# A change to a kernel

A Trainium2 kernel in raw Bass. Each change is traced through the code before it is run; then its result is given, and at the end why.

## The inputs

From the reference program:

~~~python
D_MODEL = 1024
BATCH = 1
SEQ = 256
DEPTH = 2
EPS = 1e-6
PLE_DIM = 256
N_BRANCHES = 4
CONV_CH = 512
CONV_K = 31
SSM_HEADS = 8
SSM_HEAD_DIM = 64
SSM_INNER = SSM_HEADS * SSM_HEAD_DIM
SSM_GROUPS = 2
SSM_STATE = 64
SSM_CONV = 5
SSM_CONV_CH = SSM_INNER + 2 * SSM_GROUPS * SSM_STATE
SSM_CHUNK = 128
ATT_PATTERNS = ((128, 1), (512, 4), (2048, 16))
ATT_GROUPS = len(ATT_PATTERNS)
ATT_HEADS = 8
ATT_HEAD_DIM = 64
ATT_WIDTH = ATT_HEADS * ATT_HEAD_DIM
REL_BUCKETS = 32
REL_MAX_DIST = 1024
FNET_GROUPS = 4
FNET_GROUP_DIM = 128
FNET_WIDTH = FNET_GROUPS * FNET_GROUP_DIM
FFN_DIM = 2816
N_EXPERTS = 8
TOP_K = 2
EXPERT_DIM = 3584
ATT_IN_COLS = 3 * ATT_GROUPS * ATT_WIDTH
CONV_IN_COLS = 2 * CONV_CH
SSM_IN_COLS = SSM_INNER + SSM_CONV_CH + 2 * SSM_HEADS
FNET_IN_COLS = FNET_WIDTH
OFF_CONV = ATT_IN_COLS
OFF_SSM = OFF_CONV + CONV_IN_COLS
OFF_FNET = OFF_SSM + SSM_IN_COLS
IN_COLS = OFF_FNET + FNET_IN_COLS
kernel_name = 'hybrid_parallel_mixer_encoder'
~~~

The reference program's inputs, by name, type and shape:

~~~text
x: float32 [1, 256, 1024]
p: float32 [2, 1, 256, 256]
rel_bias: float32 [32, 24]
norm_mix: float32 [2, 1024]
w_in: float32 [2, 1024, 7440]
conv_dw: float32 [2, 31, 512]
conv_dw_b: float32 [2, 512]
conv_ln_g: float32 [2, 512]
conv_ln_b: float32 [2, 512]
conv_out: float32 [2, 512, 1024]
ssm_conv_w: float32 [2, 5, 768]
ssm_conv_b: float32 [2, 768]
ssm_a_log: float32 [2, 2, 8]
ssm_dt_bias: float32 [2, 2, 8]
ssm_d: float32 [2, 8]
ssm_norm: float32 [2, 512]
ssm_out: float32 [2, 512, 1024]
attn_out: float32 [2, 512, 1024]
fnet_out: float32 [2, 512, 1024]
w_gate: float32 [2, 4, 1024, 1024]
b_gate: float32 [2, 4, 1024]
w_out: float32 [2, 1024, 1024]
norm_ffn: float32 [2, 1024]
ffn_w1: float32 [1, 1024, 2816]
ffn_w3: float32 [1, 1024, 2816]
ffn_w2: float32 [1, 2816, 1024]
moe_router: float32 [1, 1024, 8]
moe_w1: float32 [1, 8, 1024, 3584]
moe_w3: float32 [1, 8, 1024, 3584]
moe_w2: float32 [1, 8, 3584, 1024]
ple_gate: float32 [2, 1024, 1024]
ple_proj: float32 [2, 256, 1024]
final_norm: float32 [1024]
~~~

## The kernel

This version passes the check below. Parts that the changes do not touch are left out, as marked.

~~~python
from contextlib import ExitStack
import math
import numpy as np
import concourse.bass as bass
from concourse import mybir
F32 = mybir.dt.float32
F32R = mybir.dt.float32r
I32 = mybir.dt.int32
U32 = mybir.dt.uint32
ACT = mybir.ActivationFunctionType
ALU = mybir.AluOpType
AX_X = mybir.AxisListType.X
P = 128
D_MODEL = 1024
SEQ = 256
DEPTH = 2
EPS = 1e-6
PLE_DIM = 256
N_BRANCHES = 4
CONV_CH, CONV_K = 512, 31
SSM_HEADS, SSM_HEAD_DIM, SSM_GROUPS, SSM_STATE, SSM_CONV = 8, 64, 2, 64, 5
SSM_INNER = SSM_HEADS * SSM_HEAD_DIM
SSM_CONV_CH = SSM_INNER + 2 * SSM_GROUPS * SSM_STATE
ATT_PATTERNS = ((128, 1), (512, 4), (2048, 16))
ATT_GROUPS, ATT_HEADS, ATT_HEAD_DIM = 3, 8, 64
# ... lines 26 to 31 left out
OFF_SSM = OFF_CONV + 2 * CONV_CH
OFF_DT = OFF_SSM + SSM_INNER + SSM_CONV_CH
OFF_FNET = OFF_DT + 2 * SSM_HEADS
MASKED = -1e30
KT = D_MODEL // P
TT = SEQ // P
CT = CONV_CH // P
XT = SSM_CONV_CH // P
DT = 2 * SSM_HEADS
# ... lines 41 to 45 left out
COLS = BLK // KT
# ... lines 47 to 49 left out
MIX_ROUNDS = 10
DENSE_CHUNKS = FFN_DIM // COLS
EXP_CHUNKS = EXPERT_DIM // COLS
DENSE_ROUNDS = (3 * DENSE_CHUNKS + RING - 1) // RING
PASS_ROUNDS = 3 * EXP_CHUNKS // RING
PLE_BLOCKS = 5
LAYER0_ROUNDS = MIX_ROUNDS + DENSE_ROUNDS + 1
UNIT = BLK // 2
# ... lines 58 to 71 left out
AT = {}
PK = 0
for _name, _n in _PARAMS:
    AT[_name] = PK
# ... lines 76 to 84 left out
FNET, CONV, SSM, ATT = range(4)
BRANCH_OF = (3, 1, 2, 0)
N_PROJ = 59
DTC = 20
SSM_HC = 7
SSM_YC = 6
RC_EXP, RC_MASK = 6, 13
T_XBC, T_Z, T_DT, T_FN, T_V = 8, 14, 18, 19, 23
T_Q = T_V + 12
HB = N_BRANCHES // 2
LATE_BLOCKS = HB * BRANCH_BLOCKS + 4
# ... lines 96 to 101 stand in the diff
    ctx = ExitStack()
    with ctx:
        def sb(name, shape, dt=F32):
            return ctx.enter_context(nc.sbuf_tensor(name, shape, dt))
        def sem(name):
            return ctx.enter_context(nc.semaphore(name))
        scratch = nc.dram_tensor("bias_rows", [ATT_HEADS, ATT_GROUPS, 2 * SEQ], F32)
# ... lines 109 to 113 left out
        mix = sb("mix", [P, KT, SEQ])
        pk = sb("params_sb", [P, PK])
        cst = sb("constants_sb", [P, CK])
        gs = sb("gs", [P, 2, SEQ])
        gt = sb("gt", [P, 2, SEQ])
        xbcp = sb("xbcp", [P, XT, SEQ + 2 * SPAD])
        glu = sb("glu", [P, CT, SEQ + 2 * PAD])
        topi = sb("topi", [P, TT, 8], U32)
        cnt = sb("cnt", [P, 4])
# ... lines 123 to 128 stand in the diff
        glu_a = msb("glu_a", [P, 2, 2, SEQ])
        glu_s = msb("glu_s", [P, 2, 2, SEQ])
        qk = msb("qk", [P, 2 * ATT_GROUPS, HP, SEQ])
        cvfa = msb("cvfa", [P, 2 * CT * SEQ])
        v = msb("v", [P, TT, ATT_GROUPS * ATT_WIDTH])
        ex = msb("ex", [P, 2, 6, P])
        mm_ = msb("mm", [P, 2, 6, P])
        sc = msb("sc", [P, SSM_GROUPS, 6, P])
        ua = msb("ua", [P, 2, 4, P])
        dts = msb("dts", [P, 8, TT * DT])
        dt_ = msb("dt", [P, TT, DT])
# ... lines 140 to 147 left out
        ybr = msb("ybr", [P, N_BRANCHES * CT, SEQ])
# ... lines 149 to 153 left out
        cv = view(cvfa[:, :], 0, [CT, SEQ], "p (c t) -> p c t", c=CT)
        fa = view(cvfa[:, :], CT * SEQ, [2, TT, 2 * P], "p (a t c) -> p a t c", a=2, t=TT)
        cvx = view(glu_a[:, :, :, :], 0, [CT, SEQ], "p (c t) -> p c t", c=CT)
        ys = view(glu_s[:, :, :, :], 0, [TT, SSM_INNER], "p (t c) -> p t c", t=TT)
# ... lines 158 to 160 left out
        xs = view(ybr[:, :, :], 3 * CT * SEQ, [TT, SSM_INNER], "p (t c) -> p t c", t=TT)
        bias = [bias0, view(cvfa[:, :], 0, [TT, GK], "p (t k) -> p t k", t=TT)]
# ... lines 163 to 191 left out
        ps = ctx.enter_context(nc.psum_tensor("ps", [P, 8 * 512], F32))
        def bank(b, lo=0, n=512):
            return ps[:, 512 * b + lo:512 * b + lo + n]
        def par(name, i=0, n=1):
            return pk[:, AT[name] + i:AT[name] + i + n]
        def con(name, i=0, n=P):
            return cst[:, CAT[name] + i:CAT[name] + i + n]
# ... lines 199 to 208 left out
        s_hr = sem("h_tile_ready")
# ... lines 210 to 215 left out
        s_pj = sem("proj_tile_ready")
        s_pf = sem("proj_tile_copied")
        s_glu = sem("glu_ready")
        s_cvw = sem("conv_chain")
# ... lines 220 to 223 left out
        s_lns = sem("ln_sum_ready")
        s_lnc = sem("ln_chain")
# ... lines 226 to 231 left out
        s_xtc = sem("x_transposed_copied")
        s_bc = sem("bc_scores_ready")
        s_sc = sem("bc_scores_masked")
        s_ua = sem("dta_rows_ready")
        s_r = sem("cumsum_ready")
        s_hc = sem("ssm_head_chain")
        s_ex = sem("decay_ready")
        s_mm = sem("ssm_mix_ready")
        s_y = sem("ssm_y_ready")
        s_yh = sem("ssm_head_y_done")
        s_yc = sem("ssm_y_chain")
        s_ya = sem("ssm_sd_ready")
        s_yt = sem("ssm_y_transposed")
        s_ybs = sem("ssm_branch_ready")
# ... lines 246 to 260 left out
        s_sg = sem("gate_ready")
        s_bt = sem("gated_tile")
        s_mz = sem("mix_zeroed")
# ... lines 264 to 302 left out
        s_pg = sem("ple_gate_ready")
        s_pt = sem("ple_term_ready")
        s_out = sem("out_written")
        s_step = sem("pool_step")
        def wait_block(eng, r, j):
            eng.wait_ge(s_loaded[j % RING], (r + (j // RING + 1)) * 16)
# ... lines 309 to 335 left out
        def _(sp):
# ... lines 337 to 339 left out
            sp.dma_start(pk[:, :], pk_in[0]).then_inc(s_pk, 16)
# ... lines 341 to 395 left out
        def _(pe):
            def chain(dst, lhs, rhs):
                for k, (a, b) in enumerate(zip(lhs, rhs)):
                    m = pe.matmul(dst, a, b, start=k == 0, stop=k == len(lhs) - 1)
                return m
# ... lines 401 to 406 left out
            def project(l):
                base = l * N_PROJ
                def room(t):
                    if t >= 4:
                        pe.wait_ge(s_pf, base + (t - 3))
# ... lines 412 to 415 left out
                def product(dst, j, operands, first):
                    for k in range(KT):
                        if first and k % 4 == 0:
                            pe.wait_ge(s_ed, l * (2 * EARLY_BLOCKS) + (2 * j + k // 4 + 1))
# ... lines 420 to 422 left out
                    m.then_inc(s_pj, 1)
# ... lines 424 to 447 left out
                m.then_inc(s_pj, 1)
# ... lines 449 to 451 left out
                    t += 2
                assert t == T_V
                for j in range(11, 17):
# ... lines 455 to 465 stand in the diff
                pe.wait_ge(s_pf, l * N_PROJ + T_Q)
                for g in range(FNET_GROUPS):
                    if g >= 2:
                        pe.wait_ge(s_f1c, l * FNET_GROUPS + (g - 1))
                    for tt in range(TT):
                        m = pe.matmul(bank(4 + g % 2, tt * 2 * P, 2 * P), fu[:, g, tt * P:tt * P + P],
                                      con("dft_ch", 0, 2 * P), start=True, stop=True)
# ... lines 473 to 476 left out
            def fnet_tokens(l, g):
# ... lines 478 to 480 left out
                lhs = [fa[:, g % 2, tt, part * P:part * P + P] for part in range(2) for tt in range(TT)]
                rhs = [con(name, tt * SEQ, SEQ) for name in ("dft_cos", "dft_sin") for tt in range(TT)]
                chain(bank(6 if g % 2 == 0 else 3, 0, SEQ), lhs, rhs).then_inc(s_f2, 1)
            def conv_norm(l, second):
                if second:
# ... lines 486 to 492 stand in the diff
                for tt in range(TT):
                    for c in range(CT):
                        m = pe.transpose(bank(4 + tt, c * P, P), xbc[:, c, tt * P:tt * P + P], con("ident"))
                    m.then_inc(s_xt, 1)
# ... lines 497 to 537 stand in the diff
                r = l * LAYER0_ROUNDS + b
                out_j = PROJ_BLOCKS + 3 * (m_ // 4) + 1
                j = out_j + (1 if m_ % 4 >= 2 else -1)
# ... lines 541 to 544 left out
                pe.wait_ge(s_bm, l * (N_BRANCHES * KT) + b * KT + (m_ + 1))
# ... lines 546 to 549 left out
                chain(bank(6 + m_ % 2, SEQ, SEQ), tile_w(j, m_ % 2), [xn[:, k, :] for k in range(KT)]).then_inc(s_br, 1)
            def pair(l, i, half):
                n = l * UNITS + i * 8 + 4 * half
                pe.wait_ge(s_qkp, l * (2 * HP) + i * 4 + (2 * half + 2))
                def scores(u):
                    lo = 64 * (u // TT)
                    if u:
                        pe.wait_ge(s_sb, n + u)
                    for g in range(ATT_GROUPS):
                        m = pe.matmul(bank(4, g * SEQ, SEQ),
                                      qkp[lo:lo + 64, 0, g, (u % TT) * P:(u % TT) * P + P],
                                      qkp[lo:lo + 64, 1, g, :], start=True, stop=True)
# ... lines 562 to 567 stand in the diff
                        m = pe.transpose(bank(2 * (u % 2), b * P, P), sa[:, u % 2, b * P:b * P + P], con("ident"))
                    m.then_inc(s_t, 1)
                def values(u):
                    pe.wait_ge(s_tc, n + (u + 1))
                    chain(bank(2 * (u % 2), GK, 64), [pt[:, u % 2, b * P:b * P + P] for b in range(6)],
                          [v[:, b % 2, bass.ds(i * (2 * P) + (half * P + b // 2 * ATT_WIDTH + 64 * (u // TT)), 64)]
# ... lines 574 to 587 left out
                transposes(2)
                tile(3)
                transposes(3)
# ... lines 591 to 598 stand in the diff
                        pair(l, i, half)
                pe.wait_ge(s_oc, l * UNITS + UNITS)
                for c in range(CT):
                    for tt in range(TT):
                        m = pe.transpose(bank(c // 2, (c % 2) * SEQ + tt * P, P), ao[:, tt, c * P:c * P + P],
                                         con("ident"))
# ... lines 605 to 611 left out
            def branches(l):
                with pe.Fori(HB, N_BRANCHES) as b:
                    units = l * LATE_UNITS + b * BRANCH_UNITS + (-HB * BRANCH_UNITS)
                    for m_ in range(KT):
                        if m_ >= 4:
                            pe.wait_ge(s_bm, l * (N_BRANCHES * KT) + b * KT + (m_ - 1))
                        else:
                            pe.wait_ge(s_bm, l * (N_BRANCHES * KT) + b * KT + 2)
# ... lines 620 to 637 left out
            def mix_out(l):
                pe.wait_ge(s_bm, (l + 1) * (N_BRANCHES * KT) + 2)
                units = l * LATE_UNITS + HB * BRANCH_UNITS
                for m_ in range(KT):
                    if m_ >= 4:
                        pe.wait_ge(s_hr, l * (2 * KT) + (m_ - 3))
# ... lines 644 to 710 left out
            def experts(passes):
# ... lines 712 to 742 left out
                with pe.Fori(0, n_p) as q:
                    c0 = q * EXP_CHUNKS + DENSE_CHUNKS
                    u0 = q * PASS_UNITS + (DENSE_UNITS + FIRST_UNITS)
                    def step(k, cc, between=None):
# ... lines 747 to 796 left out
            def ple(l, passes):
# ... lines 798 to 801 left out
                for m_ in range(KT):
                    if m_ % 2 == 0:
                        wait_block(pe, r, m_ // 2)
                    if m_ >= 2:
                        pe.wait_ge(s_pt, l * KT + (m_ - 1))
# ... lines 807 to 813 left out
            pe.sem_inc(s_r, 2)
# ... lines 815 to 823 left out
            for j in range(KT):
                norm_sum(0, j)
            with pe.Fori(0, DEPTH) as l:
# ... lines 827 to 836 stand in the diff
                mix_out(l)
                pe.reg_mov(passes, 0)
                with pe.If(l < 1):
# ... lines 840 to 847 left out
        def _(act):
            def squares(ready):
                for j in range(KT):
                    if ready is not None:
                        act.wait_ge(s_hr, ready + (j + 1))
                    act.activation(mix[:, j, :], h[:, j, :], ACT.Square).then_inc(s_sq, 1)
            def norm_root(k):
                act.wait_ge(s_var, k + 1)
                act.activation(rms_t[:, 1, :], rms_t[:, 0, :], ACT.Sqrt).then_inc(s_sd, 1)
            def project(l):
                base = l * N_PROJ
                def tile(t, dst, func=ACT.Copy, rows=(0, SEQ)):
                    act.wait_ge(s_pj, base + (t + 1))
                    act.activation(dst, bank(t % 4, *rows), func).then_inc(s_pf, 1)
                def early_highs(j):
                    if j < EARLY_BLOCKS:
                        if j >= 3:
                            act.wait_ge(s_pj, base + proj_tiles(j - 3))
                        act.wait_ge(s_loaded[j % RING], (l * LAYER0_ROUNDS + (j // RING + 1)) * 16)
                        for u in range(2):
                            act.activation(whi[:, (2 * j + u) % SLOTS, :], ring[:, j % RING, u * UNIT:u * UNIT + UNIT],
                                           ACT.Copy).then_inc(s_eh, 1)
                early_highs(0)
                early_highs(1)
                for k in range(4):
                    act.wait_ge(s_xn, l * (2 * KT) + (2 * k + 2))
                    act.activation((hhi if k < 2 else hlo)[:, k % 2, :, :], xn[:, 2 * k:2 * k + 2, :],
                                   ACT.Copy).then_inc(s_eih, 1)
# ... lines 876 to 905 left out
            def dt_exps(l):
                act.wait_ge(s_dtc, l * DTC + 3)
                act.activation(dts[:, 3, :], dts[:, 2, :], ACT.Exp).then_inc(s_dta, 1)
                act.activation(a_neg[:, :], par("a_log", 0, DT), ACT.Exp).then_inc(s_dta, 1)
            def fnet(l):
                for g in range(FNET_GROUPS):
# ... lines 912 to 914 left out
                    act.activation(fa[:, g % 2, :, :], bank(4 + g % 2).rearrange("p (t c) -> p t c", t=TT),
                                   ACT.Copy).then_inc(s_f1c, 1)
# ... lines 917 to 919 left out
            def fnet_tokens(l, g):
                act.wait_ge(s_f2, l * FNET_GROUPS + (g + 1))
                act.activation(ybr[:, FNET * CT + g, :], bank(6 if g % 2 == 0 else 3, 0, SEQ),
                               ACT.Copy).then_inc(s_f2c, 1)
            def ssm(l):
# ... lines 925 to 961 stand in the diff
                late_inputs(l)
            def gate(l, b, m_, first_bank=6, banks=2):
# ... lines 964 to 971 stand in the diff
                    act.wait_ge(s_am, n + (u + 1))
                    act.activation(sa[:, u % 2, :], sa[:, u % 2, :], ACT.Exp, bias=ast[:, u % 2, 0:1],
                                   accum_out=ast[:, u % 2, 1:2]).then_inc(s_e, 1)
                def copy_t(u):
                    act.wait_ge(s_t, n + (u + 1))
                    act.activation(pt[:, u % 2, :], bank(2 * (u % 2), 0, GK), ACT.Copy).then_inc(s_tc, 1)
# ... lines 978 to 1001 left out
            def late_high(u, r, j):
                act.wait_ge(s_loaded[j % RING], (r + (j // RING + 1)) * 16)
                lo = u % 2 * UNIT
                act.activation(whi[:, u % SLOTS, :], ring[:, j % RING, lo:lo + UNIT], ACT.Copy).then_inc(s_th, 1)
            def late_inputs(l):
                for k in range(4):
                    act.activation(xhi[:, 2 * k:2 * k + 2, :], xn[:, 2 * k:2 * k + 2, :], ACT.Copy).then_inc(s_ih, 1)
# ... lines 1009 to 1012 left out
            def branches(l):
                free_after = (2, 2, 4, 4, 4, 4, 6, 6, 8, 8, 8, 8)
                with act.Fori(HB, N_BRANCHES) as b:
# ... lines 1016 to 1022 left out
                    act.activation(hhi[:, :, :, :].rearrange("p a b t -> p (a b) t"),
                                   ybr[:, bass.ds(b * CT, CT), :], ACT.Copy).then_inc(s_lbh, 1)
# ... lines 1025 to 1030 left out
                act.wait_ge(s_br, (l + 1) * (N_BRANCHES * KT))
                for k in range(4):
                    act.wait_ge(s_bm, l * (N_BRANCHES * KT) + ((N_BRANCHES - 1) * KT + 2 * k + 4))
                    act.activation(xhi[:, 2 * k:2 * k + 2, :], mix[:, 2 * k:2 * k + 2, :], ACT.Copy).then_inc(s_ih, 1)
# ... lines 1035 to 1038 left out
            def high(units, first, u, r, j):
# ... lines 1040 to 1042 left out
                lo = (first + u) % 2 * UNIT
                act.activation(whi[:, slot, :], ring[:, j % RING, lo:lo + UNIT], ACT.Copy).then_inc(s_wh, 1)
# ... lines 1045 to 1047 left out
            def dense():
                for k in range(4):
                    act.wait_ge(s_xn, KT + 2 * k + 2)
                    act.activation(xhi[:, 2 * k:2 * k + 2, :], xn[:, 2 * k:2 * k + 2, :], ACT.Copy).then_inc(s_xh, 1)
                highs(0, 0, 8, MIX_ROUNDS, 0)
                def chunk(c, par_, n, units, r, j, first=False):
# ... lines 1054 to 1061 left out
                    act.activation(hhi[:, par_, :, :], hid[:, :, :], ACT.Copy).then_inc(s_hh, 1)
# ... lines 1063 to 1071 left out
            def route():
                act.wait_ge(s_rc, RC_EXP)
                act.activation(rt[:, :, 1:2], rt[:, :, 0:1], ACT.Exp).then_inc(s_re, 1)
                for j in range(4):
                    act.wait_ge(s_xq, j + 1)
                    tt, half = j // 2, j % 2
                    act.activation(mix[:, tt * 4 + half * 2:tt * 4 + half * 2 + 2, :],
                                   bank(2 * tt + half).rearrange("p (c t) -> p c t", c=2), ACT.Copy).then_inc(s_xqc, 1)
            def experts():
                act.wait_ge(s_rr, 1)
                n_p = act.value_load(passes_sb[0:1, 0:1], min_val=N_EXPERTS, max_val=MAX_PASSES)
                def tokens(n):
                    for j in range(2):
                        act.wait_ge(s_xg, n * 2 + (j + 1))
                        act.activation(xhi[:, 4 * j:4 * j + 4, 0:P], bank(6 + j).rearrange("p (c t) -> p c t", c=4),
                                       ACT.Copy).then_inc(s_xgc, 1)
                def sums(n):
                    act.wait_ge(s_wu, n * PASS_UNITS + (DENSE_UNITS + FIRST_UNITS + SLOTS))
                    act.activation(yx[:, :], ps[:, 4 * 512:6 * 512], ACT.Copy).then_inc(s_edc, 1)
# ... lines 1091 to 1094 left out
                with act.Fori(0, n_p) as q:
# ... lines 1096 to 1098 left out
                    def chunk(k, cc, j, rr):
# ... lines 1100 to 1103 left out
                        if cc == EXP_CHUNKS - 2:
                            act.wait_ge(s_st, q + 1)
                            act.activation(sca[:, :], bank(6, 0, SEQ), ACT.Copy).then_inc(s_stc, 1)
                        act.wait_ge(s_ht, c0 + k + (1 - DENSE_CHUNKS))
                        act.activation(hhi[:, cc % 2, :, 0:P], bank(2 + cc % 2, 0, SEQ).rearrange(
                            "p (h t) -> p h t", h=2), ACT.Copy).then_inc(s_hh, 1)
# ... lines 1110 to 1122 left out
                sums(n_p)
            def ple(l):
                for m_ in range(KT):
# ... lines 1126 to 1132 stand in the diff
            act.wait_ge(s_relT, 1)
            act.activation(rows_sb, ps[0:ATT_HEADS, 0:3 * 512].rearrange("p (g c) -> p g c", g=3),
                           ACT.Copy).then_inc(s_relC, 1)
            act.wait_ge(s_relC, 1)
            act.dma_start(scratch.ap(), rows_sb).then_inc(s_relW, 16)
            with act.Fori(0, DEPTH) as l:
# ... lines 1139 to 1146 stand in the diff
                norm_root(l * 2 + 1)
                with act.If(l < 1):
                    dense()
# ... lines 1150 to 1154 left out
                with act.If(l < DEPTH - 1):
                    act.dma_start(pk[:, :], pk_in[DEPTH - 1]).then_inc(s_pk, 16)
            norm_root(2 * DEPTH)
        @block.vector
        def _(dve):
            def gain(k, j):
                return cst[:, bass.ds(k * KT + (CAT["gains"] + j), 1)]
            def norm(k):
                dve.wait_ge(s_ms, k + 1)
                dve.tensor_scalar(rms_t[:, 0, :], bank(7, 0, SEQ), 1.0 / D_MODEL, EPS, ALU.mult,
                                  ALU.add).then_inc(s_var, 1)
                dve.wait_ge(s_sd, k + 1)
                dve.reciprocal(rstd[:, :], rms_t[:, 1, :]).then_inc(s_rs, 1)
# ... lines 1168 to 1171 left out
            def early_low(l, j):
                for u in range(2):
                    dve.wait_ge(s_eh, l * (2 * EARLY_BLOCKS) + (2 * j + u + 1))
# ... lines 1175 to 1177 left out
            def glu_pair(l, pair):
                dve.wait_ge(s_pf, l * N_PROJ + (4 * pair + 4))
# ... lines 1180 to 1195 left out
            def conv(l, first, last):
                n = l * (CT * CONV_K)
                for op in range(first, last):
                    tap, c = divmod(op, CT)
                    if tap < 2:
                        dve.wait_ge(s_glu, l * 2 + 2)
                    col = par("conv_dw", op)
                    if tap == 0:
                        i = dve.tensor_scalar(cv[:, c, :], glu[:, c, 0:SEQ], col, par("conv_b", c), ALU.mult, ALU.add)
                    else:
                        dve.wait_ge(s_cvw, n + (op - CT + 1))
                        i = dve.scalar_tensor_tensor(out=cv[:, c, :], in0=glu[:, c, tap:tap + SEQ], scalar=col,
                                                     in1=cv[:, c, :], op0=ALU.mult, op1=ALU.add)
                    i.then_inc(s_cvw, 1)
            def ssm_conv(l, first, last):
                n = l * (XT * SSM_CONV)
                for c in range(first, last):
                    dve.wait_ge(s_pf, l * N_PROJ + (T_XBC + c + 1))
# ... lines 1214 to 1222 left out
            def time_steps(l):
                dve.wait_ge(s_pf, l * N_PROJ + (T_DT + 1))
# ... lines 1225 to 1254 left out
                link(dve.scalar_tensor_tensor(out=dt_flat, in0=dts[:, 1, :], scalar=2.0, in1=dts[:, 2, :],
                                              op0=ALU.mult, op1=ALU.add))
                dve.wait_ge(s_dta, l * 2 + 2)
                for tt in range(TT):
                    i = dve.scalar_tensor_tensor(out=dta[:, tt, :], in0=dt_[:, tt, :], scalar=-1.0, in1=a_neg[:, :],
                                                 op0=ALU.mult, op1=ALU.mult)
# ... lines 1261 to 1276 stand in the diff
                dve.wait_ge(s_lnc, l * 5 + 4)
                for c in range(CT):
                    i = dve.tensor_tensor(cvx[:, c, :], cvx[:, c, :], rstd[:, :], ALU.mult)
                i.then_inc(s_lnc, 1)
            def ssm_scores(l):
                for g in range(SSM_GROUPS):
                    dve.wait_ge(s_bc, l * 2 + (g + 1))
                    src = bank(6 + g)
                    dve.tensor_tensor(sc[:, g, 0, :], src[:, 0:P], con("upto"), ALU.mult)
                    dve.tensor_copy(sc[:, g, 1, :], src[:, P:2 * P])
                    dve.tensor_tensor(sc[:, g, 2, :], src[:, 3 * P:4 * P], con("upto"), ALU.mult)
                    dve.tensor_tensor(sc[:, g, 3, :], src[:, 0:P], con("from"), ALU.mult)
# ... lines 1289 to 1297 stand in the diff
                        dve.wait_ge(s_r, n + (g + 3))
                        for part in range(4):
                            dve.tensor_tensor_reduce(dg[:, part, :], bank(g, part * P, P), con("ident"), -1.0, 0.0, ALU.mult,
                                                     ALU.add, nb[:, g, part:part + 1]).then_inc(s_hc, 1)
                        dve.wait_ge(s_hc, c0 + 4)
                        dve.tensor_tensor(nb[:, g, 4:5], bank(g, P - 1, 1), nb[:, g, 0:1], ALU.add).then_inc(s_hc, 1)
                        dve.tensor_tensor(nb[:, g, 5:6], bank(g, 3 * P, 1), nb[:, g, 3:4], ALU.add).then_inc(s_hc, 1)
                        dve.wait_ge(s_hc, c0 + 6)
                        for b, (row, col) in enumerate(((0, 0), (1, 4), (1, 1), (2, 2), (2, 5), (3, 3))):
# ... lines 1307 to 1332 stand in the diff
                dve.wait_ge(s_yh, l * SSM_HEADS + SSM_HEADS)
                dve.tensor_tensor(ys[:, :, :], ys[:, :, :], z[:, :, :], ALU.mult).then_inc(s_yc, 1)
                dve.wait_ge(s_yc, c0 + 1)
                for tt in range(TT):
                    if tt:
                        dve.wait_ge(s_yc, c0 + 1 + tt)
                    dve.tensor_tensor_reduce(ysq[:, :], ys[:, tt, :], ys[:, tt, :], 1.0, 0.0, ALU.mult, ALU.add,
                                             yst[:, tt:tt + 1]).then_inc(s_yc, 1)
                dve.wait_ge(s_yc, c0 + 3)
                dve.tensor_scalar(yst[:, 2:4], yst[:, 0:2], 1.0 / SSM_INNER, EPS, ALU.mult, ALU.add).then_inc(s_yc, 1)
                dve.wait_ge(s_ya, l + 1)
                dve.reciprocal(yst[:, 6:8], yst[:, 4:6]).then_inc(s_yc, 1)
                dve.wait_ge(s_yc, c0 + 5)
                for tt in range(TT):
                    i = dve.tensor_scalar(ys[:, tt, :], ys[:, tt, :], yst[:, 6 + tt:7 + tt], None, ALU.mult)
                i.then_inc(s_yc, 1)
# ... lines 1349 to 1355 stand in the diff
                n = l * UNITS + i * 8 + 4 * half
                def biased(u):
                    dve.wait_ge(s_s, n + (u + 2))
                    if u % TT == 0:
                        dve.wait_ge(s_bia[u // TT], (l * HP + i * 2 + (half + 1)) * (16 * TT))
                    if u >= 2:
                        dve.wait_ge(s_t, n + (u - 1))
                    dve.scalar_tensor_tensor(out=sa[:, u % 2, :], in0=bank(4, 0, GK),
                                             scalar=float(ATT_HEAD_DIM) ** -0.5, in1=bias[u // TT][:, u % TT, :],
                                             op0=ALU.mult, op1=ALU.add).then_inc(s_sb, 1)
# ... lines 1366 to 1391 left out
                inverse(2)
                tile(3)
                scaled(2)
# ... lines 1395 to 1401 stand in the diff
                        pair(l, i, half)
            def late_low(units, u, j):
                dve.wait_ge(s_th, units + (u + 1))
                lo = u % 2 * UNIT
                dve.tensor_tensor(wlo[:, u % SLOTS, :], ring[:, j % RING, lo:lo + UNIT], whi[:, u % SLOTS, :],
# ... lines 1407 to 1412 left out
            def branches(l):
# ... lines 1414 to 1431 left out
                dve.wait_ge(s_bm, (l + 1) * (N_BRANCHES * KT) + 2)
                input_low(l, 4, mix)
                for u in range(2, 8):
                    late_low(l * LATE_UNITS + HB * BRANCH_UNITS, u, PROJ_BLOCKS + u // 2)
# ... lines 1436 to 1442 stand in the diff
                lo = (first + u) % 2 * UNIT
                dve.tensor_tensor(wlo[:, slot, :], ring[:, j % RING, lo:lo + UNIT], whi[:, slot, :],
                                  ALU.subtract).then_inc(s_wl, 1)
# ... lines 1446 to 1525 left out
            def experts():
# ... lines 1527 to 1540 left out
                def add(n, m_):
# ... lines 1542 to 1544 left out
                    dve.tensor_tensor(h[:, m_, :], h[:, m_, :], bank(6 + m_ % 2, 0, SEQ), ALU.add).then_inc(s_ea, 1)
# ... lines 1546 to 1576 left out
                for m_ in range(KT):
                    add(n_p, m_)
                dve.memset(cnt[:, 3:4], 0.0).then_inc(s_h, 1)
            def ple(l):
# ... lines 1581 to 1591 stand in the diff
            dve.wait_ge(s_cst, 16)
# ... lines 1593 to 1598 stand in the diff
                early_low(l, 8)
                conv(l, 8, 16)
                for j in range(3):
# ... lines 1602 to 1604 left out
                conv(l, 16, 24)
                early_low(l, 13)
                time_steps(l)
# ... lines 1608 to 1615 stand in the diff
                attention(l)
                branches(l)
                mix_out(l)
# ... lines 1619 to 1627 left out
        def _(pool):
# ... lines 1629 to 1642 left out
            with pool.Fori(0, DEPTH) as l:
# ... lines 1644 to 1646 left out
                pool.wait_ge(s_pj, l * N_PROJ + T_Q)
                pool.sem_inc(s_step, 1)
                with pool.Fori(0, SSM_HEADS // SSM_GROUPS) as hh:
                    pool.wait_ge(s_dtc, l * DTC + DTC)
                    n = l * SSM_HEADS + hh * 2
                    for g in range(SSM_GROUPS):
                        pool.wait_ge(s_r, n + (g + 1))
                        for d in range(2):
                            for tt in range(TT):
                                col = dta[:, tt, bass.ds(hh + (d * SSM_HEADS + g * 4), 1)]
                                k = pool.tensor_tensor(ua[:, g, 2 * d + tt, :], con("upto" if d == 0 else "from"),
                                                       col.to_broadcast([P, P]), ALU.mult)
                        k.then_inc(s_ua, 1)
                pool.wait_ge(s_lns, l * 2 + 2)
# ... lines 1661 to 1670 stand in the diff
                        pool.tensor_copy(dst[:, :, :, ::-1] if which == 0 else dst, src).then_inc(s_qkp, 1)
                    with pool.If(i < HP - 1):
                        for slot in range(2):
# ... lines 1674 to 1688 left out
def _expert_blocks(w1, w3, w2):
    parts = [_swiglu_blocks(*w) for w in zip(w1, w3, w2)]
# ... lines 1691 to 1693 left out
def _mixer_blocks(w_in, w_gate, branch_out, w_out):
    c = OFF_CONV
    conv = [_cols(w_in, c + o, c + o + COLS) for o in (0, CONV_CH, COLS, CONV_CH + COLS)]
    xbc = OFF_SSM + SSM_INNER
    parts = conv + [_cols(w_in, xbc, OFF_DT), _cols(w_in, OFF_SSM, xbc),
# ... lines 1699 to 1709 left out
def _constants():
# ... lines 1711 to 1717 left out
    parts = {"ident": np.eye(P), "upto": t[:, None] <= t[None], "from": t[:, None] >= t[None],
             "before": t[:, None] < t[None], "ones": np.ones((P, P)), "slots": np.tile(t, (P, 1)),
# ... lines 1720 to 1735 left out
def kernel(x, p, rel_bias, norm_mix, w_in, conv_dw, conv_dw_b, conv_ln_g, conv_ln_b, conv_out, ssm_conv_w,
# ... lines 1737 to 1751 left out
    def params(l):
        parts = {
# ... lines 1754 to 1784 left out
~~~

## The check

Each version is built for the chip and then run in the instruction-level simulator with its race detector on. The run must end, and the outputs must be finite and agree with the reference within bounds. A version can fail by a data race, a semaphore race, a deadlock, NaN or inf, wrong values, a read of memory that it has not written, or a refusal by the build. The simulator fills memory that was never written with NaN and refuses most reads of bytes that still belong to an earlier tile.

## Change 1, to the kernel above

~~~diff
--- before.py
+++ after.py
@@ -96,6 +96,7 @@
 EARLY_BLOCKS = 17
 BRANCH_UNITS, LATE_UNITS = 2 * BRANCH_BLOCKS, 2 * LATE_BLOCKS
 UNITS = ATT_HEADS * TT
+CONV_LATE = CT * CONV_K - 28
 HP = ATT_HEADS // 2
 GK = ATT_GROUPS * SEQ
 def trunk_program(nc, x, wm, wd, we, wp, pk_in, cst_in, onehot, relb, out):
@@ -123,6 +124,7 @@
         passes_sb = sb("passes", [P, 1], I32)
         rstd = sb("rstd", [P, SEQ])
         rms_t = sb("rms_t", [P, 2, SEQ])
+        half_b = sb("half_b_gate", [P, N_BRANCHES * KT])
         mixers = ExitStack()
         def msb(name, shape, dt=F32):
             return mixers.enter_context(nc.sbuf_tensor(name, shape, dt))
@@ -455,11 +457,16 @@
                     token_major(j, t)
                     t += 2
                 assert t == T_Q
-            def query_key(l, i, t):
+            def query_key(l, t):
                 j = 17 + t // 2
                 if t % 2 == 0:
-                    wait_block(pe, l * LAYER0_ROUNDS + i, j)
-                pe.wait_ge(s_pf, l * N_PROJ + i * 12 + (T_Q + t - 3))
+                    wait_block(pe, l * LAYER0_ROUNDS, j)
+                if t < 2:
+                    pe.wait_ge(s_xtc, l * TT + (t + 1))
+                elif t < 4:
+                    pe.wait_ge(s_sc, l * 2 + (t - 1))
+                else:
+                    pe.wait_ge(s_pf, l * N_PROJ + (T_Q + t - 3))
                 chain(bank(4 + t % 4, 0, SEQ), tile_w(j, t % 2),
                       [xn[:, k, :] for k in range(KT)]).then_inc(s_pj, 1)
             def fnet(l):
@@ -486,7 +493,7 @@
                     pe.wait_ge(s_lnc, l * 5 + 2)
                 else:
                     pe.wait_ge(s_cvw, l * (CT * CONV_K) + CT * CONV_K)
-                chain(bank(7, second * SEQ, SEQ), [con("ones")] * CT, [cv[:, t, :] for t in range(CT)]).then_inc(s_lns, 1)
+                chain(bank(2 + second, SEQ, SEQ), [con("ones")] * CT, [cv[:, t, :] for t in range(CT)]).then_inc(s_lns, 1)
             def x_token_major(l):
                 pe.wait_ge(s_xa, l * XT + XT)
                 pe.wait_ge(s_f1c, l * FNET_GROUPS + FNET_GROUPS)
@@ -497,41 +504,42 @@
             def ssm_prep(l):
                 pe.wait_ge(s_f2c, l * FNET_GROUPS + FNET_GROUPS)
                 for g in range(SSM_GROUPS):
-                    if g == 1:
-                        pe.wait_ge(s_lnc, l * 5 + 3)
                     lo = g * SSM_STATE
                     for tt in range(TT):
                         m = pe.matmul(bank(6 + g, tt * SEQ, SEQ), xbc[lo:lo + SSM_STATE, CT, tt * P:tt * P + P],
                                       xbc[lo:lo + SSM_STATE, CT + 1, :], start=True, stop=True)
                     m.then_inc(s_bc, 1)
-            def ssm_heads(l):
-                with pe.Fori(0, 2) as i:
-                    pe.wait_ge(s_pf, l * N_PROJ + T_Q)
-                    pe.wait_ge(s_xtc, l * TT + TT)
-                    pe.wait_ge(s_sc, l * 2 + 2)
-                    for step in range(2):
-                        n = l * SSM_HEADS + i * 4 + 2 * step
-                        for g in range(SSM_GROUPS):
-                            pe.wait_ge(s_ua, n + (g + 1))
-                            for part in range(4):
-                                m = pe.matmul(bank(g, part * P, P), con("ones"), ua[:, g, part, :], start=True, stop=True)
-                            m.then_inc(s_r, 1)
-                        for t in range(4):
-                            query_key(l, i, 4 * step + t)
-                        for g in range(SSM_GROUPS):
-                            pe.wait_ge(s_mm, n + (g + 1))
-                            for tt, parts in enumerate((((0, 0), (3, 0), (4, 1)), ((1, 0), (2, 1), (5, 1)))):
-                                m = chain(bank(2 + g, tt * 64, 64), [mm_[:, g, b, :] for b, _ in parts],
-                                          [xs[:, s, bass.ds(i * P + (step * 64 + g * 256), 64)] for _, s in parts])
-                            m.then_inc(s_y, 1)
-                    for t in range(8, 12):
-                        query_key(l, i, t)
+            def cumsums(l, hh):
+                for g in range(SSM_GROUPS):
+                    pe.wait_ge(s_ua, l * SSM_HEADS + (2 * hh + g + 1))
+                    for part in range(4):
+                        m = pe.matmul(bank(g, part * P, P), con("ones"), ua[:, g, part, :], start=True, stop=True)
+                    m.then_inc(s_r, 1)
+            def head_y(l, hh):
+                for g in range(SSM_GROUPS):
+                    pe.wait_ge(s_mm, l * SSM_HEADS + (2 * hh + g + 1))
+                    for tt, parts in enumerate((((0, 0), (3, 0), (4, 1)), ((1, 0), (2, 1), (5, 1)))):
+                        lo = hh * 64 + g * 256
+                        m = chain(bank(2 + g, tt * 64, 64), [mm_[:, g, b, :] for b, _ in parts],
+                                  [xs[:, s, lo:lo + 64] for _, s in parts])
+                    m.then_inc(s_y, 1)
+            def query_key_heads(l):
+                cumsums(l, 0)
+                for hh in range(SSM_HEADS // SSM_GROUPS):
+                    for t in range(5):
+                        query_key(l, 5 * hh + t)
+                        if hh >= 2 and t == 2:
+                            conv_norm(l, hh - 2)
+                    head_y(l, hh)
+                    if hh < SSM_HEADS // SSM_GROUPS - 1:
+                        cumsums(l, hh + 1)
+                for t in range(20, 24):
+                    query_key(l, t)
             def ssm_out(l):
                 pe.wait_ge(s_yc, l * SSM_YC + SSM_YC)
-                pe.wait_ge(s_pf, l * N_PROJ + N_PROJ)
                 for c in range(CT):
                     for tt in range(TT):
-                        m = pe.transpose(bank(4 + c // 2, (c % 2) * SEQ + tt * P, P), ys[:, tt, c * P:c * P + P],
+                        m = pe.transpose(bank(c // 2, (c % 2) * SEQ + tt * P, P), ys[:, tt, c * P:c * P + P],
                                          con("ident"))
                 m.then_inc(s_yt, 1)
             def branch_tile(l, b, m_):
@@ -562,6 +570,8 @@
                     m.then_inc(s_s, 1)
                 def transposes(u):
                     pe.wait_ge(s_e, n + (u + 1))
+                    if u == 0:
+                        pe.wait_ge(s_ybs, l + 1)
                     if u >= 2:
                         pe.wait_ge(s_oc, n + (u - 1))
                     for b in range(2 * ATT_GROUPS):
@@ -591,8 +601,8 @@
                 values(2)
                 values(3)
             def attention(l):
+                pe.wait_ge(s_pf, l * N_PROJ + N_PROJ)
                 with pe.Fori(0, HB) as i:
-                    pe.wait_ge(s_ybs, l + 1)
                     pe.wait_ge(s_yc, l * SSM_YC + 1)
                     pe.wait_ge(s_lna, l * (CT + 1) + (CT + 1))
                     for half in range(2):
@@ -827,10 +837,8 @@
                 project(l)
                 fnet(l)
                 x_token_major(l)
-                conv_norm(l, 0)
-                conv_norm(l, 1)
                 ssm_prep(l)
-                ssm_heads(l)
+                query_key_heads(l)
                 ssm_out(l)
                 attention(l)
                 branches(l)
@@ -925,37 +933,43 @@
                 for c in range(XT):
                     act.wait_ge(s_xc, l * (XT * SSM_CONV) + (c + 1) * SSM_CONV)
                     act.activation(xbc[:, c, :], xbc[:, c, :], ACT.Silu).then_inc(s_xa, 1)
-            def conv_norm(l):
+            def conv_root(l):
                 act.wait_ge(s_lnc, l * 5 + 3)
                 act.activation(rms_t[:, 1, :], rms_t[:, 0, :], ACT.Sqrt).then_inc(s_lna, 1)
+            def conv_silu(l):
                 act.wait_ge(s_lnc, l * 5 + 5)
                 for c in range(CT):
                     act.activation(ybr[:, CONV * CT + c, :], cvx[:, c, :], ACT.Silu, bias=par("ln_b", c),
                                    scale=par("ln_g", c)).then_inc(s_lna, 1)
-            def ssm_heads(l):
+            def query_key(l, t):
+                act.wait_ge(s_pj, l * N_PROJ + (T_Q + t + 1))
+                act.activation(qk[:, t // HP, t % HP, :], bank(4 + t % 4, 0, SEQ), ACT.Copy).then_inc(s_pf, 1)
+            def decay(l, hh, g):
+                n = l * SSM_HEADS + 2 * hh + g
+                act.wait_ge(s_hc, n * SSM_HC + SSM_HC)
+                act.activation(ex[:, g, :, :], ex[:, g, :, :], ACT.Exp).then_inc(s_ex, 1)
+            def query_key_heads(l):
                 for tt in range(TT):
                     act.wait_ge(s_xt, l * TT + (tt + 1))
                     act.activation(xs[:, tt, :], bank(4 + tt), ACT.Copy).then_inc(s_xtc, 1)
-                with act.Fori(0, 2) as i:
-                    def query_key(t):
-                        act.wait_ge(s_pj, l * N_PROJ + i * 12 + (T_Q + t + 1))
-                        act.activation(qk[:, bass.ds(i * ATT_GROUPS + t // HP, 1), t % HP, :], bank(4 + t % 4, 0, SEQ),
-                                       ACT.Copy).then_inc(s_pf, 1)
-                    for step in range(2):
-                        n = l * SSM_HEADS + i * 4 + 2 * step
-                        for g in range(SSM_GROUPS):
-                            query_key(4 * step + g)
-                            act.wait_ge(s_hc, (n + g) * SSM_HC + SSM_HC)
-                            act.activation(ex[:, g, :, :], ex[:, g, :, :], ACT.Exp).then_inc(s_ex, 1)
-                        query_key(4 * step + 2)
-                        query_key(4 * step + 3)
-                    for t in range(8, 12):
-                        query_key(t)
+                for hh in range(SSM_HEADS // SSM_GROUPS):
+                    decay(l, hh, 0)
+                    query_key(l, 5 * hh)
+                    decay(l, hh, 1)
+                    for t in range(1, 4):
+                        query_key(l, 5 * hh + t)
+                    if hh == 3:
+                        conv_root(l)
+                    query_key(l, 5 * hh + 4)
+                conv_silu(l)
+                query_key(l, 20)
                 act.wait_ge(s_yc, l * SSM_YC + 4)
                 act.activation(yst[:, 4:6], yst[:, 2:4], ACT.Sqrt).then_inc(s_ya, 1)
+                for t in range(21, 24):
+                    query_key(l, t)
                 act.wait_ge(s_yt, l + 1)
                 for c in range(CT):
-                    m = act.activation(ybr[:, SSM * CT + c, :], bank(4 + c // 2, (c % 2) * SEQ, SEQ), ACT.Copy,
+                    m = act.activation(ybr[:, SSM * CT + c, :], bank(c // 2, (c % 2) * SEQ, SEQ), ACT.Copy,
                                        scale=par("ssm_norm", c))
                 m.then_inc(s_ybs, 1)
                 act.wait_ge(s_lna, l * (CT + 1) + (CT + 1))
@@ -964,8 +978,8 @@
                 n = l * (N_BRANCHES * KT) + b * KT
                 act.wait_ge(s_br, n + (m_ + 1))
                 act.wait_ge(s_bm, n + (m_ + 1))
-                act.activation(gs[:, m_ % 2, :], bank(first_bank + m_ % banks, SEQ, SEQ), ACT.Sigmoid,
-                               bias=pk[:, bass.ds(b * KT + (AT["b_gate"] + m_), 1)]).then_inc(s_sg, 1)
+                act.activation(gs[:, m_ % 2, :], bank(first_bank + m_ % banks, SEQ, SEQ), ACT.Tanh,
+                               bias=half_b[:, bass.ds(b * KT + m_, 1)], scale=0.5).then_inc(s_sg, 1)
             def pair(l, i, half):
                 n = l * UNITS + i * 8 + 4 * half
                 def probs(u):
@@ -1126,7 +1140,8 @@
                     act.wait_ge(s_pl, l * KT + (KT + m_ + 1))
                     if m_ >= 2:
                         act.wait_ge(s_pt, l * KT + (m_ - 1))
-                    act.activation(gs[:, m_ % 2, :], bank(2 * (m_ % 2) + 1, 0, SEQ), ACT.Sigmoid).then_inc(s_pg, 1)
+                    act.activation(gs[:, m_ % 2, :], bank(2 * (m_ % 2) + 1, 0, SEQ), ACT.Tanh,
+                                   scale=0.5).then_inc(s_pg, 1)
             act.dma_start(relb_sb, relb).then_inc(s_relL, 16)
             act.wait_ge(s_x, 16)
             squares(None)
@@ -1139,8 +1154,7 @@
                 norm_root(l * 2)
                 project(l)
                 fnet(l)
-                conv_norm(l)
-                ssm_heads(l)
+                query_key_heads(l)
                 attention(l)
                 branches(l)
                 squares(l * (2 * KT))
@@ -1261,16 +1275,17 @@
                     i.then_inc(s_dtc, 1)
                     done += 1
                 assert done == DTC, done
-            def conv_norm(l):
+            def conv_center(l):
                 dve.wait_ge(s_lns, l * 2 + 1)
                 for c in range(CT):
-                    i = dve.scalar_tensor_tensor(out=cvx[:, c, :], in0=bank(7, 0, SEQ), scalar=-1.0 / CONV_CH,
+                    i = dve.scalar_tensor_tensor(out=cvx[:, c, :], in0=bank(2, SEQ, SEQ), scalar=-1.0 / CONV_CH,
                                                  in1=cv[:, c, :], op0=ALU.mult, op1=ALU.add)
                 i.then_inc(s_lnc, 1)
                 dve.wait_ge(s_lnc, l * 5 + 1)
                 dve.tensor_tensor(cv[:, :, :], cvx[:, :, :], cvx[:, :, :], ALU.mult).then_inc(s_lnc, 1)
+            def conv_scale(l):
                 dve.wait_ge(s_lns, l * 2 + 2)
-                dve.tensor_scalar(rms_t[:, 0, :], bank(7, SEQ, SEQ), 1.0 / CONV_CH, EPS, ALU.mult,
+                dve.tensor_scalar(rms_t[:, 0, :], bank(3, SEQ, SEQ), 1.0 / CONV_CH, EPS, ALU.mult,
                                   ALU.add).then_inc(s_lnc, 1)
                 dve.wait_ge(s_lna, l * (CT + 1) + 1)
                 dve.reciprocal(rstd[:, :], rms_t[:, 1, :]).then_inc(s_lnc, 1)
@@ -1289,9 +1304,9 @@
                     dve.tensor_copy(sc[:, g, 4, :], src[:, 2 * P:3 * P])
                     dve.tensor_tensor(sc[:, g, 5, :], src[:, 3 * P:4 * P], con("from"), ALU.mult).then_inc(s_sc, 1)
             def ssm_heads(l):
-                with dve.Fori(0, SSM_HEADS // SSM_GROUPS) as hh:
-                    dve.wait_ge(s_sc, l * 2 + 2)
-                    dve.wait_ge(s_xtc, l * TT + TT)
+                dve.wait_ge(s_sc, l * 2 + 2)
+                dve.wait_ge(s_xtc, l * TT + TT)
+                for hh in range(SSM_HEADS // SSM_GROUPS):
                     n = l * SSM_HEADS + hh * 2
                     for g in range(SSM_GROUPS):
                         c0 = (n + g) * SSM_HC
@@ -1307,26 +1322,31 @@
                             i = dve.tensor_scalar(ex[:, g, b, :], bank(g, row * P, P), nb[:, g, col:col + 1], 0.0,
                                                   ALU.add, ALU.min)
                         i.then_inc(s_hc, 1)
-                        if g == 1:
-                            head_mix(l, hh, n, 0)
+                    head_mix(l, hh, n, 0)
                     head_mix(l, hh, n, 1)
+                    if hh < 2:
+                        conv(l, CONV_LATE + 14 * hh, CONV_LATE + 14 * hh + 14)
+                    elif hh == 2:
+                        conv_center(l)
+                    else:
+                        conv_scale(l)
                     for g in range(SSM_GROUPS):
                         head_y(l, hh, n, g)
             def head_mix(l, hh, n, g):
                 dve.wait_ge(s_ex, n + (g + 1))
                 for lo, hi, tt, d in ((0, 2, 0, 0), (2, 3, 1, 0), (3, 4, 0, 1), (4, 6, 1, 1)):
                     i = dve.scalar_tensor_tensor(out=mm_[:, g, lo:hi, :], in0=ex[:, g, lo:hi, :],
-                                                 scalar=dt_[:, tt, bass.ds(hh + (d * SSM_HEADS + g * 4), 1)],
+                                                 scalar=dt_[:, tt, hh + d * SSM_HEADS + g * 4:hh + d * SSM_HEADS + g * 4 + 1],
                                                  in1=sc[:, g, lo:hi, :], op0=ALU.mult, op1=ALU.mult)
                 i.then_inc(s_mm, 1)
                 dve.wait_ge(s_mm, n + (g + 1))
             def head_y(l, hh, n, g):
                 dve.wait_ge(s_y, n + (g + 1))
+                lo, head = hh * 64 + g * 256, hh + g * 4
                 for tt in range(TT):
-                    i = dve.scalar_tensor_tensor(out=ys[:, tt, bass.ds(hh * 64 + g * 256, 64)],
-                                                 in0=xs[:, tt, bass.ds(hh * 64 + g * 256, 64)],
-                                                 scalar=pk[:, bass.ds(hh + (AT["ssm_d"] + g * 4), 1)],
-                                                 in1=bank(2 + g, tt * 64, 64), op0=ALU.mult, op1=ALU.add)
+                    i = dve.scalar_tensor_tensor(out=ys[:, tt, lo:lo + 64], in0=xs[:, tt, lo:lo + 64],
+                                                 scalar=par("ssm_d", head), in1=bank(2 + g, tt * 64, 64),
+                                                 op0=ALU.mult, op1=ALU.add)
                 i.then_inc(s_yh, 1)
             def ssm_out(l):
                 c0 = l * SSM_YC
@@ -1349,7 +1369,9 @@
             def gated(l, b, m_, first_bank=6, banks=2):
                 n = l * (N_BRANCHES * KT) + b * KT
                 dve.wait_ge(s_sg, n + (m_ + 1))
-                dve.tensor_tensor(gt[:, m_ % 2, :], gs[:, m_ % 2, :], bank(first_bank + m_ % banks, 0, SEQ), ALU.mult).then_inc(s_bt, 1)
+                dve.scalar_tensor_tensor(out=gt[:, m_ % 2, :], in0=gs[:, m_ % 2, :], scalar=1.0,
+                                         in1=bank(first_bank + m_ % banks, 0, SEQ), op0=ALU.add,
+                                         op1=ALU.mult).then_inc(s_bt, 1)
                 dve.wait_ge(s_bt, n + (m_ + 1))
                 dve.tensor_tensor(mix[:, m_, :], mix[:, m_, :], gt[:, m_ % 2, :], ALU.add).then_inc(s_bm, 1)
             def pair(l, i, half):
@@ -1395,7 +1417,6 @@
                 inverse(3)
                 scaled(3)
             def attention(l):
-                dve.memset(mix[:, :, :], 0.0).then_inc(s_mz, 1)
                 with dve.Fori(0, HB) as i:
                     dve.wait_ge(s_mz, l + 1)
                     for half in range(2):
@@ -1436,7 +1457,8 @@
             def mix_out(l):
                 for m_ in range(KT):
                     dve.wait_ge(s_wo, l * KT + (m_ + 1))
-                    dve.tensor_tensor(h[:, m_, :], h[:, m_, :], bank(m_ % 4, 0, SEQ), ALU.add).then_inc(s_hr, 1)
+                    dve.scalar_tensor_tensor(out=h[:, m_, :], in0=bank(m_ % 4, 0, SEQ), scalar=0.5, in1=h[:, m_, :],
+                                             op0=ALU.mult, op1=ALU.add).then_inc(s_hr, 1)
             def low(units, first, u, r, j):
                 slot = (first + u) % SLOTS
                 dve.wait_ge(s_wh, units + (u + 1))
@@ -1581,11 +1603,12 @@
                 dve.wait_ge(s_h, l + 1)
                 for m_ in range(KT):
                     dve.wait_ge(s_pg, l * KT + (m_ + 1))
-                    dve.tensor_tensor(mix[:, m_, :], gs[:, m_ % 2, :], bank(2 * (m_ % 2), 0, SEQ),
-                                      ALU.mult).then_inc(s_pt, 1)
+                    dve.scalar_tensor_tensor(out=mix[:, m_, :], in0=gs[:, m_ % 2, :], scalar=1.0,
+                                             in1=bank(2 * (m_ % 2), 0, SEQ), op0=ALU.add, op1=ALU.mult).then_inc(s_pt, 1)
                 dve.wait_ge(s_pt, l * KT + KT)
                 for m_ in range(KT):
-                    dve.tensor_tensor(h[:, m_, :], h[:, m_, :], mix[:, m_, :], ALU.add).then_inc(s_hr, 1)
+                    dve.scalar_tensor_tensor(out=h[:, m_, :], in0=mix[:, m_, :], scalar=0.5, in1=h[:, m_, :],
+                                             op0=ALU.mult, op1=ALU.add).then_inc(s_hr, 1)
             dve.sem_inc(s_bm, 2)
             dve.sem_inc(s_ea, 2)
             dve.wait_ge(s_zero, 2)
@@ -1593,6 +1616,7 @@
             with dve.Fori(0, DEPTH) as l:
                 norm(l * 2)
                 dve.wait_ge(s_pk, l * 16 + 16)
+                dve.tensor_scalar(half_b[:, :], par("b_gate", 0, N_BRANCHES * KT), 0.5, None, ALU.mult)
                 early(l)
                 early_low(l, 7)
                 conv(l, 0, 8)
@@ -1608,8 +1632,8 @@
                 for j in range(14, EARLY_BLOCKS):
                     early_low(l, j)
                     conv(l, 8 * j - 88, 8 * j - 80)
-                conv(l, 8 * EARLY_BLOCKS - 88, CT * CONV_K)
-                conv_norm(l)
+                dve.memset(mix[:, :, :], 0.0).then_inc(s_mz, 1)
+                conv(l, 8 * EARLY_BLOCKS - 88, CONV_LATE)
                 ssm_scores(l)
                 ssm_heads(l)
                 ssm_out(l)
@@ -1661,10 +1685,10 @@
                 pool.sem_inc(s_step, 1)
                 load_bias(l, 0, 1)
                 with pool.Fori(0, HP) as i:
-                    pool.wait_ge(s_pf, l * N_PROJ + N_PROJ)
+                    pool.wait_ge(s_pf, l * N_PROJ + i + (T_Q + 21))
                     n = l * UNITS + i * 4
                     pool.wait_ge(s_s, n + 1)
-                    pool.wait_ge(s_yc, l * SSM_YC + 1)
+                    pool.wait_ge(s_mm, l * SSM_HEADS + SSM_HEADS)
                     for which in range(2):
                         src = qk[:, which * ATT_GROUPS:(which + 1) * ATT_GROUPS, bass.ds(i, 1), :]
                         dst = qkp[:, which, :, :].rearrange("p g (o t) -> p g o t", o=1)
~~~

### Trace

1. The hunks, in order.
- `CONV_LATE` = 4·31−28 = 96; new SBUF tensor `half_b`.
- PE `query_key`: t runs 0..23 statically, banks 4..7, waits on `s_xtc`, `s_sc`, `s_pf`.
- PE `conv_norm`: output moves from bank 7 to `bank(2 + second, SEQ, SEQ)`.
- `ssm_prep` loses its `s_lnc` wait. `cumsums`, `head_y` and `query_key_heads` replace the loop; its three opening waits go.
- PE `ssm_out`: banks 0,1; the `s_pf` wait moves to `attention`; the `s_ybs` wait moves to `transposes(0)`.
- ACT: `conv_root`, `conv_silu`, `decay`, `query_key` reordered; the SSM copy reads banks 0,1.
- Gates become Tanh with scale 0.5; DVE uses (gs+1) and a later 0.5.
- DVE `conv_center` reads bank 2, `conv_scale` bank 3; heads unrolled, with 28 late conv ops.
- The `mix` memset moves earlier; DVE writes `half_b`.
- Pool: the `qkp` copies wait on `s_pf` and `s_mm`.

2. Arithmetic. sigmoid(x+b) = 0.5·(1+tanh(0.5x+0.5b)). The gated tiles are doubled, `mix_out` is linear, and the sum is multiplied by 0.5. `ple` does likewise. Each `scalar_tensor_tensor` has at most one PSUM input. Counts: T_Q = 35, 35+24 = 59 = N_PROJ. Late conv ops are 96..109 and 110..123, ending at 124. `wait_block` for t=12 once gave (r+1+17//RING+1); it now gives (r+23//RING+1), equal if RING = 6; RING is left out.

3. Bank 2, upper half. PE order at hh=2: `query_key` 10,11,12, `conv_norm(l,0)`, 13, 14, `head_y(2)`. `conv_norm(l,0)` waits `s_cvw` ≥ 124. DVE order at hh=1: `head_mix` twice, conv 110..123, then `head_y(l,1,n,0)`, which waits `s_y` ≥ 3 and reads `bank(2, tt*64, 64)`. So `s_cvw` = 124 comes before that read. Can PE write bank 2 while DVE still reads it?

4. What PE has observed first: `cumsums(l,2)` waits `s_ua` ≥ 5, 6; besides the early `s_dtc` count, Pool waits only `s_r` ≥ 5, 6, the increments of `cumsums(1)` after the initial 2. `query_key(10)` waits `s_pf` ≥ 35+7, (11) ≥ 43, (12) ≥ 35+9 = 44. That 44 is ACT's copy of t=8, in the hh=1 group, behind `decay(1,1)` only. The chain stops at `s_hc` of hh=1, which is short of DVE `head_y(1)`.

5. Correction to the reach of step 4: `query_key(12)` needs only t=8, but the line at the start of the DVE group loop (1296–1297) and the lines after `if second:` are printed in the diff context; the former adds no wait for PE, and the latter only those on `s_lnc` and `s_cvw`. No printed PE wait up to `conv_norm(l,0)` names `s_yh` or any DVE count later than `s_cvw` = 124. Timing: DVE finishes op 123 and at once issues `head_y(1)`, since `s_y` ≥ 3 was posted during the 14 conv ops. PE meanwhile ran `cumsums(2)` and three query_key chains. If these are done within the conv ops, PE is parked on `s_cvw` and starts four matmuls into bank 2, columns 256..511, all 128 partitions, exactly as DVE reads columns 0..127 of the same bank. If PE is later, the accesses remain unordered by any semaphore. The Trainium skill, "PSUM — Partial Sum Buffer", states that a different address in the same bank and quadrant still collides and that guarding must go by bank. The conflict stands.

6. The same bank a moment later. DVE `conv_center` at hh=2 comes after `head_mix(2,0)` and `head_mix(2,1)`, which raise `s_mm` to 5 and 6. It reads `bank(2, SEQ, SEQ)` four times. PE `head_y(l,2)` waits `s_mm` ≥ 5 and writes `bank(2, tt*64, 64)`. Both are released by `head_mix`, and `s_lnc` is waited on by PE only at `conv_norm(l,1)`, in hh=3. PE write and DVE read of bank 2 are unordered: a second conflict.

7. Bank 3. `conv_norm(l,1)` waits `s_lnc` ≥ 2, the end of `conv_center`. DVE follows that directly with `head_y(2,0)` and `head_y(2,1)`, the latter reading `bank(3, tt*64, 64)`. PE's preceding waits are `s_pf` ≥ 35+14 = 49 at t=17, the copy of t=13, behind `decay(2,1)`. Nothing orders the bank 3 write after that read. Then `conv_scale` reads `bank(3, SEQ, SEQ)` after `s_mm` = 8, which also releases PE `head_y(3)` g=1 into bank 3. Two further conflicts of the same kind.

8. Same-byte reuse in banks 2,3 closes: PE `head_y(hh)` waits `s_mm`, posted by DVE after its `head_y(hh−1)`. A `start=True` clears bits only, and each chain is contiguous on PE, so the sums survive.

9. Banks 0,1. PE `cumsums(hh+1)` follows `head_y(hh)`, whose `s_mm` ≥ 2hh+2 lies behind `s_ex`, behind `s_hc`, so DVE's reads are finished. `cumsums(0)` lost `s_pf` ≥ T_Q, but `fnet` waits `s_pf` ≥ l·59+T_Q earlier on PE. `ssm_out` waits `s_yc` ≥ 6, after every head. `transposes(0)` waits `s_ybs` before reusing bank 0.

10. Banks 4..7. t=0,1 wait `s_xtc` ≥ 1, 2; t=2,3 wait `s_sc` ≥ 1, 2; t=4 waits `s_pf` ≥ 36, the copy of t=0; t=23 waits 55, the copy of t=19. `attention` waits 59 before bank 4. These hold.

11. Deadlock? ACT `decay(hh,0)` needs `cumsums(hh)`, issued after PE `head_y(hh−1)`, which needs `decay(hh−1,·)`, earlier on ACT. At hh=3: ACT copies 15..18, then `conv_root` waits `s_lnc` ≥ 3. DVE `conv_scale` needs `s_lns` ≥ 2, from PE after t=17, needing copy 13 and `conv_center`; both are available. PE t=18, 19 need copies 14, 15. DVE then waits `s_lna` ≥ 1 from `conv_root`. ACT t=20 precedes the `s_yc` ≥ 4 wait; PE issues 20..23 (copies 16..19) before `ssm_out`. No cycle appears.

12. Remaining places. Pool trip i waits `s_pf` ≥ 56+i, the copy of t=20+i, the last `qk` slot with t%4 = i. Whether `qkp` aliases `ex` or `mm_` is left out. `load_bias` into `cvfa` follows `s_lns` ≥ 2, after PE's last read of `cv`. `half_b` is written once per layer, after `s_pk`, long before `s_br` and `s_bm` release the gate. The moved memset follows `early`, whose waits are left out; ACT's read of `mix` in `squares` precedes `norm` through `s_sq` and `s_ms`.

13. Weighing. Arithmetic, counts and liveness hold. The new placement of the layer-norm sums in banks 2 and 3 leaves four PE-write against DVE-read pairs in one bank, at disjoint columns, with no semaphore between them. The first is `conv_norm(0,0)` against DVE `head_y(0,1,·,0)`, met in layer 0 at hh=2. The bytes differ, so the version would pass only if the detector judged by address; the check counts bank conflicts. The forecast is a data race.

Verdict before the run: it fails with a data race (chance of passing: 30 in 100).

### Result

The version failed with a data race.

~~~text
PsumBankConflict: PSUM bank conflict (core 0): PE WRITE(ps) and the earlier DVE READ(ps) both use PSUM bank 2, partitions 0-31, and nothing orders them: the earlier instruction is DVE instruction #324 and engine PE is only synchronized with DVE instructions through #322.
Prior Instruction I-8121 : DVE TensorScalarPtr out=[dt.float32@glu_s_set+576:[[1024, 128], [1, 64]]] in=[dt.float32@ybr_set+3648:[[4096, 128], [1, 64]], dt.float32@params_sb_set+209:[[952, 128], [1, 1]], dt.float32@ps_set+1088:[[4096, 128], [1, 64]]] op0=AluOpType.mult reverse0=False op1=AluOpType.add reverse1=False apply_transpose=False is_tensor_scalar_addr=False is_scalar_tensor_tensor=True is_tensor_tensor_scan=False negate_second_output=False  update:S[ssm_head_y_done]++1
Current Instruction I-2257 :  PE Matmult wait:S[conv_chain]>=R[PE_tmp_2254] out=[dt.float32@ps_set+1280:[[4096, 128], [1, 256]]] in=[dt.float32@cvfa_set:[[2048, 128], [1, 256]], dt.float32@constants_sb_set+512:[[2096, 128], [1, 128]]] start_tensor_calc=True stop_tensor_calc=False tile_size=(128, 128) tile_position=(0, 0) 
~~~

## Trying a fix

Step 5 found it: the message's PE write at ps+1280 is `conv_norm(l, 0)` in bank 2's upper half; DVE #324 is `head_y`, reading ps+1088. PE's `conv_chain` wait reaches only #322. Steps 6 and 7 name three sibling pairs; each needs a PE wait.

~~~diff
--- before.py
+++ after.py
@@ -530,5 +530,8 @@
                         query_key(l, 5 * hh + t)
                         if hh >= 2 and t == 2:
+                            pe.wait_ge(s_yh, l * SSM_HEADS + 2 * hh)
                             conv_norm(l, hh - 2)
+                    if hh >= 2:
+                        pe.wait_ge(s_lnc, l * 5 + (2 * hh - 3))
                     head_y(l, hh)
                     if hh < SSM_HEADS // SSM_GROUPS - 1:
~~~

Waiting for `s_yh` 4 and 6 puts both sums after DVE's previous head reads; waiting for `s_lnc` 1 and 3 puts `head_y` after DVE's sum reads. DVE can post all four counts from work that PE has already issued, so no cycle appears. The remaining risk is a fault this stop hid: Pool's earlier `qkp` copies, whose aliases are left out, or the attention phase's banks. A pass is likely. Chance of passing: 83 in 100.

The patched version passed the check.

The `s_yh` wait at `hh` = 2 orders the reported pair, and with the other new waits the run leaves no conflict the check sees; the patched version was not run on a chip. The patch cures the fault. It orders a little more than the rule asks: `s_yh` ≥ 4 also waits for the bank 3 read at hh=1, where 3 would cover bank 2, and `s_lnc` holds both groups though each sum shares one bank. No run tested the waits separately.

## Why change 1 failed

The rule that decides is the Trainium skill's, "PSUM — Partial Sum Buffer": two engines in one bank and quadrant need ordering even at disjoint columns. Before the change the sums lay in bank 7, which `head_y` does not touch, and `ssm_prep` waited for `s_lnc` ≥ 3 before reusing that bank.

By that page a chip would raise a collision error and likely return wrong reads where the accesses overlap in time; not run.

The trace in hindsight. Steps 3 to 5 decided it, and the missing order that they find is the one reported; the run does not show step 5's timing. The result settles step 13's doubt: for two engines' accesses in PSUM the detector judges by bank and quadrant, not address. The three further conflicts of steps 6 and 7 were not reached in the failing run; the patched version orders them too, so the pass does not show that each alone would have failed. Left-out lines bear on step 2 (RING = 6), step 5's "No printed PE wait" and step 12 (`qkp` aliasing, the memset's ordering). The patch leaves the lines of steps 2 and 12 alone, so the pass supports them, in the simulator only. Step 12 has one access wrong: the printed line of `squares` writes `mix` and reads `h`, so what must precede the memset on ACT is a write.

To carry over. When a matmul output moves into the unused columns of a PSUM bank that another engine already uses, list every access to that bank. For each two accesses by different engines in the same 32-partition quadrant, reads and writes alike, find the wait or chain of waits that orders them. Check what the producer issues right after the increment that PE waits on, since those instructions are not covered by the wait.
